# A change to a kernel

A Trainium2 kernel in raw Bass. Each change is traced through the code before it is run; then its result is given, and at the end why.

## The inputs

From the reference program:

~~~python
D_MODEL = 1024
BATCH = 1
SEQ = 512
DEPTH = 1
CHUNK = 64
POOL_WIDTH = D_MODEL // 2
POOL_GROUPS = 4
POOL_GROUP_DIM = POOL_WIDTH // POOL_GROUPS
POOL_WINDOWS = (2, 4, 8, 16)
CONV_WIDTH = D_MODEL // 2
CONV_K = 31
D_FF = 4 * D_MODEL
IN_COLS = POOL_WIDTH + 2 * CONV_WIDTH + 2 * D_MODEL
EPS = 1e-6
DEPTH_2 = 2
N_A_LAYERS = DEPTH_2 // 2
N_B_LAYERS = DEPTH_2 - N_A_LAYERS
A_HEADS = 8
A_DK = 128
A_DV = 128
A_CONV = 4
A_CHUNK = 64
A_QK = A_HEADS * A_DK
A_V = A_HEADS * A_DV
A_IN = 2 * A_QK + 2 * A_V + 2 * A_HEADS
B_HEADS = 16
B_KV_HEADS = 4
B_GROUP = B_HEADS // B_KV_HEADS
B_DH = 64
B_WINDOW = 128
B_BLOCK = 128
FFN_DIM = 2816
FFN_CONV = 3
_drawn_inputs = setup_inputs
def setup_inputs(seed=0):
    out = dict(first_inputs(seed))
    for name, value in second_inputs(seed + 1).items():
        if name != "x":
            out[name + "_2"] = value
    return out
def setup_inputs(seed=0):
    import zlib
    import numpy as np
    out = dict(_drawn_inputs(seed))
    spreads = {}
    factors = {'conv_ln_b': 5.376,
     'a_onorm_2': 3.128,
     'kv_norm_2': 4.917,
     'kv_b_2': 5.575,
     'b_norm_2': 8.0,
     'b_b_q_2': 8.0,
     'b_b_o_2': 14.699,
     'f_conv_b_2': 4.492,
     'b_sinks_2': 8.0}
    for name, (base, spread) in spreads.items():
        noise = np.random.default_rng([zlib.crc32(name.encode()), seed]).standard_normal(out[name].shape)
        drawn = base * np.exp(spread * noise) if base else spread * noise
        out[name] = __import__('jax').numpy.asarray(drawn.astype(out[name].dtype))
    for name, factor in factors.items():
        out[name] = (out[name] * factor).astype(out[name].dtype)
    return out
~~~

## The kernel

This version passes the check below. Parts that the changes do not touch are left out, as marked.

~~~python
from contextlib import ExitStack
import numpy as np
import concourse.bass as bass
from concourse import mybir
from concourse.alu_op_type import AluOpType as ALU
ACT = mybir.ActivationFunctionType
F32 = mybir.dt.float32
F32R = mybir.dt.float32r
P = 128
T = 512
NCH = T // P
D = 1024
# ... lines 13 to 60 left out
def build(nc, io):
    with ExitStack() as ctx:
# ... lines 63 to 88 left out
        def S(name):
            name = shared(name)[0]
            if name not in sems:
                sems[name] = ctx.enter_context(nc.semaphore(name))
            return sems[name]
# ... lines 94 to 114 left out
        ps = [ctx.enter_context(nc.psum_tensor(f"ps{b}", [P, 512], F32)) for b in range(8)]
# ... lines 116 to 176 left out
        def blocks(pe, bank, s, pair, first, n, at=0, wait=None):
# ... lines 178 to 186 left out
        def part_blocks(pe, bank, s, pair, first, end, total=KT, wait=None):
# ... lines 188 to 254 left out
        def open_late(pe, r, pair, tag, spare, late=2):
            wait = pair_wait(tag)(pe)
            for s in range(3):
# ... lines 258 to 260 left out
                elif s == 2:
# ... lines 262 to 284 left out
        def square(act, tag, m, src, scale=1.0):
            if m > 1:
                act.wait_ge(S(tag + "_ss"), count(tag + "_ss", max(1, m - 2)))
            nc.scalar.activation(tile(SQ, m % 2), src, ACT.Square, scale=scale).then_inc(S(tag + "_sq"), 1)
# ... lines 289 to 322 left out
        def spread(pe, src, bank):
            for c in range(NCH):
                last = pe.transpose(ps[bank][:, c * P:(c + 1) * P], src[:, c:c + 1].broadcast_to([P, P]), ident)
# ... lines 326 to 331 left out
        def norm_pe(pe, tag, n=KT, bank=2):
            sums_last(pe, tag, n, bank)
            pe.wait_ge(S(tag + "_rt"), count(tag + "_rt", 1))
            spread(pe, tok[:, NCH:2 * NCH], bank + 1).then_inc(S(tag + "_row"), 1)
        def norm_row(act, tag, bank=2):
            act.wait_ge(S(tag + "_row"), count(tag + "_row", 1))
            nc.scalar.activation(R[:], ps[bank + 1][:], ACT.Copy).then_inc(S(tag + "_R"), 1)
        def pair_wait(tag):
            def wait(pe):
                def at(k):
                    pe.wait_ge(S(tag + "_hi"), count(tag + "_hi", k + 1))
                    pe.wait_ge(S(tag + "_lo"), count(tag + "_lo", k + 1))
                return at
            return wait
        def x_loaded(eng, m):
            eng.wait_ge(S(f"x_in{m // 2}"), 16)
        o = 0
        yo = 0
        def carve_y(n):
            nonlocal yo
            yo += n
            assert yo <= KT * T
            return Y[:, yo - n:yo]
        AU = [carve(T + APAD + 1) for _ in range(2)]
        AC = [carve(T) for _ in range(2)]
        AT = [carve(T) for _ in range(2)]
        KQ = carve(2 * T)
        KQv = KQ.rearrange("p (c n t) -> p c n t", c=NCH, n=2)
        VT, GT = carve(T), carve(T)
        KG, KD, VR = carve(T), carve(T), carve(T)
        DT, EG, QD = carve(T), carve(T), carve(T)
        LA = carve_y(2 * T)
        LAv = LA.rearrange("p (c n t) -> p c n t", c=NCH, n=2)
        XB, WT = carve_y(T), carve_y(T)
        TC, TTC, TTF = carve_y(NCH * 64), carve_y(NCH * 64), carve_y(T)
        VN = [carve_y(P) for _ in range(2)]
        ST = [carve_y(P) for _ in range(2)]
        O2 = carve_y(T)
        HC = HEADS * NCH
        BA = carve(NCH * 16)
        BAv = BA.rearrange("p (c n) -> p n c", c=NCH)
        BETA, G, NGC, EGC, EGL, EKD, Z1, Z2 = (carve(HC) for _ in range(8))
        NEA = carve(HEADS)
        TK = carve(32)
        SUMK, SUMQ, SUMO = carve(NCH), carve(NCH), carve(NCH)
        GROW = carve(P)
        SQO = carve(T)
        gc_rows = nc.dram_tensor("gc_rows", (HEADS, T), F32, kind="Internal").ap()
        assert o <= NSCR
        def v3(ap):
            return ap.rearrange("p (c t) -> p c t", c=NCH)
        def over_tokens(ap):
            return ap.unsqueeze(2).broadcast_to([P, NCH, P])
        def over_chunks(ap):
            return ap.unsqueeze(1).broadcast_to([P, NCH, P])
        ZEROS = 11
        PER = dict(d_c0=3, d_tap=9, d_th=4, d_qkv=3, d_gate=1, d_sq=8, d_tr=2, d_trv=1, d_gb=16,
                   d_gram=1, d_s1=4, d_sq_eps=1, d_sqk=1, d_mask=1, d_dt=4, d_eg=1, d_la=8, d_tt=14, d_t=2, d_ptr=2,
                   d_px=12, d_x=16, d_pt=12, d_ttr=10, d_ttc=12, d_pw=2, d_wt=2, d_pv=4, d_vn=4,
                   d_po=1, d_ps=3, d_s=3, d_osq=4, d_oms=1, d_orow=1, d_o1=1, d_ro=1, d_o2=1, o_hi=1, o_lo=1)
        def head_count(h):
            def at(name, k):
                return count(name, h * PER[name] + k)
            return at
        def chunk(ap, c):
            return ap[:, c * P:(c + 1) * P]
        def square64(ap, c, b):
            return ap[64 * b:64 * b + 64, c * 64:c * 64 + 64]
        def pair64(ap, i):
            return ap[:, i * P:(i + 1) * P]
        def diagonal(ap, c, b):
            return ap[64 * b:64 * b + 64, c * P + 64 * b:c * P + 64 * b + 64]
        def tt_of(c):
            return chunk(TTF, c)
        def two(ap):
            return ap.rearrange("p (c t) -> p c t", c=2)
        def columns(ap, l, bit):
            return ap.rearrange("p (b two w) -> p b two w", two=2, w=2 ** l)[:, :, bit, :]
        def level(l):
            return cst[:, C_LVL + l * P:C_LVL + l * P + 64]
        ident64 = level(6)
        def twice(ap):
            return ap.unsqueeze(1).broadcast_to([P, 2, 64])
        def transposed64(pe, out, src, c):
            for b in range(2):
                last = pe.matmul(square64(out, c % 2, b), square64(src, c, b), ident64[64 * b:64 * b + 64, :],
                                 start=True, stop=True)
            return last
        def o_wait(pe):
            def at(k):
                pe.wait_ge(S("o_hi"), count("o_hi", k + 1))
                pe.wait_ge(S("o_lo"), count("o_lo", k + 1))
            return at
        def token_major_kq(pe, at):
            pe.wait_ge(S("d_qkv"), at("d_qkv", 2))
            for n in range(2):
                for c in range(NCH):
                    last = pe.transpose(chunk(ps[5 - n], c), KQv[:, c, n, :], ident)
                last.then_inc(S("d_tr"), 1)
        def delta_pe(pe, h, more):
            at = head_count(h)
            r = rnd(U_DELTA, h + 1)
            def out_part(s, first, end):
                if first == 0:
                    pe.wait_ge(S(f"w_hi{s}"), count(f"w_hi{s}", rnd(U_AOUT, 0) + 1))
                    pe.wait_ge(S(f"w_lo{s}"), count(f"w_lo{s}", rnd(U_AOUT, 0) + 1))
                    if s < 2:
                        pe.wait_ge(S(f"evac{s + 2}"), count(f"evac{s + 2}", rnd(U_AOUT, 0)))
                if first < KT - 1:
                    part_blocks(pe, open_bank(s, 4), s, pairB, first, min(end, KT - 1), wait=o_wait(pe))
            def part(s, first, n):
                if not more:
                    if s < 2:
                        out_part(s, first, first + n)
                    return
                if first == 0:
                    unit_wait(pe, r, s)
                last = part_blocks(pe, s % 2, s, pairA, first, first + n)
                if first + n == KT:
                    last.then_inc(S(f"unit_done{s}"), 1)
            def fill(l):
                if l < 5:
                    part(1, 2 * (l - 1), 2)
                else:
                    part(2, 2 * (l - 5), 2)
            pe.wait_ge(S("d_sq"), at("d_sq", 2 * NCH))
            for c in range(NCH):
                last = pe.matmul(ps[4 - c // 2][:, (c % 2) * 256:(c % 2 + 1) * 256], KQv[:, c, 0, :],
                                 KQ[:, c * 256:(c + 1) * 256], start=True, stop=True)
            last.then_inc(S("d_gram"), 1)
            part(0, 0, 3)
            pe.wait_ge(S("d_qkv"), at("d_qkv", 3))
            pe.wait_ge(S("d_o2"), at("d_o2", 0))
            for c in range(NCH):
                last = pe.transpose(chunk(ps[7], c), chunk(VT, c), ident)
            last.then_inc(S("d_trv"), 1)
            pe.wait_ge(S("zeros"), count("zeros", ZEROS))
            for i in range(2):
                pe.wait_ge(S("d_tt"), at("d_tt", i + 1))
                for c in (2 * i, 2 * i + 1):
# ... lines 472 to 478 stand in the diff
                        if i:
                            pe.wait_ge(S("d_la"), at("d_la", 6))
# ... lines 481 to 487 stand in the diff
                                                 square64(TC, c, b), start=True, stop=True)
                        else:
                            last = pe.matmul(square64(ps[4 + i], c % 2, 1), LAv[0:64, c, 0, 64:P],
                                             square64(TC, c, 0), start=True, stop=True)
                    last.then_inc(S("d_px"), 1)
                    if l > 1:
                        for c in (2 * i, 2 * i + 1):
                            last = transposed64(pe, ps[6 + i], TC, c)
                        last.then_inc(S("d_ttr"), 1)
                fill(l)
                for i in range(2):
                    pe.wait_ge(S("d_x"), at("d_x", 2 * l + 3 + i))
# ... lines 500 to 511 stand in the diff
                        else:
                            last = pe.matmul(square64(ps[6 + i], c % 2, 0), square64(XB, 4 + c, 1),
                                             diagonal(TTF, c, 1), start=True, stop=True)
                    last.then_inc(S("d_pt"), 1)
            for i in range(2):
                pe.wait_ge(S("d_tt"), at("d_tt", 13 + i))
                if i == 0:
                    pe.matmul(chunk(ps[3], 0), tt_of(0), chunk(VR, 0), start=True, stop=True).then_inc(S("d_pv"), 1)
                for c in (2 * i, 2 * i + 1):
                    last = pe.matmul(chunk(ps[4 + i], c % 2), chunk(KG, c), tt_of(c), start=True, stop=True)
                last.then_inc(S("d_pw"), 1)
            for c in range(NCH):
                val = ps[3 + 4 * (c % 2)][:, 0:P]
                if c:
                    pe.wait_ge(S("d_wt"), at("d_wt", c // 2 + 1))
                    pe.wait_ge(S("d_s"), at("d_s", c))
                    pe.matmul(val, chunk(WT, c), ST[c % 2], start=False, stop=True).then_inc(S("d_pv"), 1)
                    pe.matmul(chunk(ps[6], c), chunk(QD, c), ST[c % 2], start=True, stop=False)
                if c < NCH - 1:
                    pe.matmul(ps[3 + 4 * ((c + 1) % 2)][:, 0:P], tt_of(c + 1), chunk(VR, c + 1), start=True, stop=False)
                pe.wait_ge(S("d_vn"), at("d_vn", c + 1))
                if c < NCH - 1:
                    pe.matmul(ps[2][:, (c % 2 + 1) * P:(c % 2 + 2) * P], chunk(KD, c), VN[c % 2],
                              start=True, stop=True).then_inc(S("d_ps"), 1)
                if more:
                    part(2, 4 + c, 1)
                elif c:
                    if c == 1:
                        pe.wait_ge(S("d_wt"), at("d_wt", 2))
                    out_part(2, 2 * (c - 1), 2 * c)
                last = pe.matmul(chunk(ps[6], c), LAv[:, c, 1, :], VN[c % 2], start=c == 0, stop=True)
            last.then_inc(S("d_po"), 1)
            if more:
                part(3, 0, 3)
                token_major_kq(pe, head_count(h + 1))
                part(3, 3, 3)
            else:
                out_part(2, 6, KT - 1)
                out_part(3, 0, 5)
            pe.wait_ge(S("d_o1"), at("d_o1", 1))
            for c in range(NCH):
                last = pe.transpose(chunk(ps[7], c), chunk(KG, c), ident)
            last.then_inc(S("d_ro"), 1)
            if more:
                part(3, 6, 2)
            else:
                out_part(3, 5, KT - 1)
        def head_col(ap, h, c=0, n=1):
            return ap[:, bass.ds(h * NCH + c, n)]
        def conv_c0(act, h, k):
            act.wait_ge(S(f"evac{k}"), count(f"evac{k}", rnd(U_DELTA, h) + 1))
            nc.scalar.activation(AC[k % 2], AU[k % 2][:, APAD:APAD + T], ACT.Copy,
                                 scale=half[:, bass.ds(8 + (k * 8 + h) * 4 + 3, 1)]).then_inc(S("d_c0"), 1)
        def conv_tanh(act, h, k):
            at = head_count(h)
            if k < 3:
                act.wait_ge(S("d_tap"), at("d_tap", 3 * (k + 1)))
            else:
                act.wait_ge(S(f"evac{k}"), count(f"evac{k}", rnd(U_DELTA, h) + 1))
            nc.scalar.activation(AT[k % 2], AC[k % 2], ACT.Tanh).then_inc(S("d_th"), 1)
        def conv_act(act, h, k):
            if k < 3:
                conv_c0(act, h, k)
            conv_tanh(act, h, k)
        def token_squares(act, at, name, ready, n, bank, sums, squares):
            act.wait_ge(S(ready), at(ready, n))
            for c in range(NCH):
                nc.scalar.activation(chunk(squares, c), chunk(ps[bank], c), ACT.Square,
                                     accum_out=sums[:, c:c + 1]).then_inc(S(name), 1)
        def kq_squares(act, at):
            token_squares(act, at, "d_sq", "d_tr", 1, 5, SUMK, tile(SQ, 0))
            token_squares(act, at, "d_sq", "d_tr", 2, 4, SUMQ, tile(SQ, 1))
        def decay_start(act, h):
            act.wait_ge(S("d_gb"), head_count(h)("d_gb", 16))
            nc.scalar.activation(EG, DT, ACT.Exp).then_inc(S("d_eg"), 1)
        def decay_end(act, h):
            act.wait_ge(S("d_mask"), head_count(h)("d_mask", 1))
            for c in range(NCH):
                nc.scalar.activation(chunk(DT, c), chunk(DT, c), ACT.Exp, bias=head_col(NGC, h, c))\
                    .then_inc(S("d_dt"), 1)
        def delta_act(act, h, more):
            at = head_count(h)
            a = nc.scalar
            r = rnd(U_DELTA, h + 1)
            for i in range(2):
                act.wait_ge(S("d_ptr"), at("d_ptr", i + 1))
                a.activation(pair64(TC, i), ps[4 - i][:, 0:P], ACT.Copy).then_inc(S("d_t"), 1)
# ... lines 599 to 602 left out
            for l in range(1, 6):
                for i in range(2):
                    n = 2 * (l - 1) + i + 1
                    act.wait_ge(S("d_ttr"), at("d_ttr", n))
                    if l < 5:
                        a.activation(pair64(TTC, i), ps[6 + i][:, 0:P], ACT.Copy).then_inc(S("d_ttc"), 1)
                    else:
                        for b in range(2):
                            half_ = slice(64 * b, 64 * b + 64)
                            a.activation(two(TTF[:, 2 * i * P:2 * (i + 1) * P])[half_, :, half_],
                                         two(ps[6 + i][:, 0:P])[half_], ACT.Copy).then_inc(S("d_ttc"), 1)
                if more:
                    if l == 1:
                        conv_c0(act, h + 1, 0)
                    elif l == 2:
                        ahead(act, split_hi, r, 1)
                    elif l == 3:
                        act.wait_ge(S("d_la"), at("d_la", 8))
                        decay_start(act, h + 1)
                    elif l == 4:
# ... lines 623 to 646 left out
        def conv_dve(dve, h, k, step, bank=None):
# ... lines 648 to 651 left out
            elif step < 4:
# ... lines 653 to 669 left out
        def delta_dve(dve, h, more):
# ... lines 671 to 689 left out
            for c in range(NCH):
                dve.wait_ge(S("d_dt"), at("d_dt", c + 1))
                g = ps[4 - c // 2][:, (c % 2) * 256:(c % 2 + 1) * 256].rearrange("p (n t) -> p n t", n=2)
                v.scalar_tensor_tensor(out=LAv[:, c, :, :], in0=g, scalar=TK[:, 16 + c:17 + c],
                                       in1=chunk(DT, c).unsqueeze(1).broadcast_to([P, 2, P]),
                                       op0=ALU.mult, op1=ALU.mult).then_inc(S("d_la"), 1)
                if c % 2:
                    i = c // 2
                    x = two(pair64(XB, i))
                    dve.wait_ge(S("d_la"), at("d_la", c + 1))
                    for b in range(2):
                        half_ = slice(64 * b, 64 * b + 64)
                        v.tensor_tensor(x[half_], LAv[half_, 2 * i:2 * i + 2, 0, half_],
                                        twice(level(0))[half_], ALU.mult).then_inc(S("d_x"), 1)
                    dve.wait_ge(S("d_x"), at("d_x", 2 * i + 2))
                    v.tensor_tensor(two(pair64(TTC, i)), twice(ident64), x, ALU.subtract).then_inc(S("d_tt"), 1)
# ... lines 706 to 714 left out
            for l in range(1, 7):
                for i in range(2):
                    dve.wait_ge(S("d_px"), at("d_px", 2 * l - 1 + i))
                    if l < 6:
                        v.tensor_tensor(two(pair64(XB, i)), two(ps[4 + i][:, 0:P]), twice(level(l)), ALU.mult)\
                            .then_inc(S("d_x"), 1)
                    else:
                        v.tensor_copy(pair64(XB, 2 + i)[64:P], ps[4 + i][64:P, 0:P]).then_inc(S("d_x"), 1)
# ... lines 723 to 727 left out
                elif l == 2:
                    split(0)
                elif l == 3:
                    v.tensor_tensor(v3(QD), KQv[:, :, 1, :], v3(EG), ALU.mult).then_inc(S("d_la"), 1)
                    conv(0, 1)
                elif l == 4:
# ... lines 734 to 737 left out
                elif l == 5:
# ... lines 739 to 743 left out
                for i in range(2):
                    dve.wait_ge(S("d_pt"), at("d_pt", 2 * l - 1 + i))
                    if l < 6:
                        t = columns(pair64(TC, i), l, 0)
                        v.tensor_tensor(t, t, columns(ps[6 + i][:, 0:P], l, 0), ALU.subtract).then_inc(S("d_tt"), 1)
                    else:
                        v.tensor_scalar(two(TTF[:, 2 * i * P:2 * (i + 1) * P])[0:64, :, 64:P],
                                        two(ps[6 + i][:, 0:P])[0:64], -1.0, None, ALU.mult).then_inc(S("d_tt"), 1)
            for c in range(NCH):
# ... lines 753 to 765 left out
                elif c == 1:
                    dve.wait_ge(S("d_la"), at("d_la", 8))
                    conv(0, 4)
                elif c == 2:
# ... lines 770 to 816 left out
        def residual_act(act, base, tag, g, pair, end=False, opened=False):
            for i in range(2):
                for k in range(SLOTS):
# ... lines 820 to 822 left out
                    elif not (end and m >= KT - LEAD or opened and m < SLOTS):
# ... lines 824 to 1311 left out
        def second_block_dve(dve):
# ... lines 1313 to 1315 left out
            v.memset(TTF, 0.0).then_inc(S("zeros"), 1)
            levels = cst[64:P, C_LVL:C_LVL + 6 * P].rearrange("p (l b t) -> p l b t", l=6, b=2)
            v.tensor_copy(levels[:, :, 0, :], levels[:, :, 1, :]).then_inc(S("zeros"), 1)
            for b in range(2):
                half_ = slice(64 * b, 64 * b + 64)
                v.tensor_copy(ident64[half_], ident[half_, half_]).then_inc(S("zeros"), 1)
# ... lines 1322 to 1515 left out
        def _(act):
# ... lines 1517 to 1557 left out
            for i in range(4):
                for k in range(SLOTS):
# ... lines 1560 to 1565 left out
                    elif i > 1 and k == 0:
# ... lines 1567 to 1848 left out
        def _(pool):
# ... lines 1850 to 1857 left out
            for g, window in enumerate(POOL_WINDOWS):
# ... lines 1859 to 1861 left out
                src, shift = u, 1
                while shift < window:
# ... lines 1864 to 1867 left out
                    g_.tensor_tensor(dst[:, lo:UPW], src[:, lo:UPW], src[:, lo - shift:UPW - shift], ALU.add)\
                        .then_inc(S("pool_step"), 1)
                    step += 1
                    src, shift = dst, 2 * shift
                pool.wait_ge(S("pool_step"), count("pool_step", step))
                dst = PAB[step % 2]
                g_.tensor_scalar(dst[:, 16:UPW], src[:, 16:UPW], 1.0 / window, 0.0, ALU.mult, ALU.add)\
# ... lines 1875 to 1878 left out
                g_.tensor_tensor(dst[:, 16:32], src[:, 16:32], inv, ALU.mult).then_inc(S("pool_step"), 1)
# ... lines 1880 to 1895 left out
            def lo_part(tag, m, src, dst, ready=None):
                pool.wait_ge(S(tag + "_hi"), count(tag + "_hi", ready if ready is not None else m + 1))
                g_.tensor_tensor(tile(dst[1], m), src, tile(dst[0], m).bitcast(F32), ALU.subtract)\
# ... lines 1899 to 1917 left out
    at = [0]
# ... lines 1919 to 2004 left out
    row = np.concatenate([inp["a_A_log_2"][0], inp["a_dt_bias_2"][0], inp["b_sinks_2"][0][heads], -slopes[heads]])
# ... lines 2006 to 2023 left out
~~~

## The check

Each version is built for the chip and then run in the instruction-level simulator with its race detector on. The run must end, and the outputs must be finite and agree with the reference within bounds. A version can fail by a data race, a semaphore race, a deadlock, NaN or inf, wrong values, a read of memory that it has not written, or a refusal by the build. The simulator fills memory that was never written with NaN and refuses most reads of bytes that still belong to an earlier tile. The race detector takes semaphore waits and drains, with what follows from them, as order. Queue order serves between TensorE's matmuls and transposes, except in the row-tile case below; on another engine it does not order a compute instruction's write after an earlier compute instruction's read, whatever the distance. It also counts as data races, when nothing orders them, two engines on one PSUM bank and 32-partition quadrant, reads included; two matmuls from different row tiles of one tiling mode into one bank and quadrant; and two Pool instructions in which different Q7 cores both read or both write the same 16 partitions, the cores being counted from each operand's start partition. A wait on an engine's compute instruction covers its earlier compute instructions. Most reads of SBUF or PSUM bytes last written under another tensor's name are refused, padding included.

## Change 1, to the kernel above

~~~diff
--- before.py
+++ after.py
@@ -472,7 +472,41 @@
                     last = transposed64(pe, ps[4 - i], TTC, c)
                 last.then_inc(S("d_ptr"), 1)
                 part(0, 5 if i else 3, 3 if i else 2)
+            def crossed_level(l):
+                for i in range(2):
+                    pe.wait_ge(S("d_tt"), at("d_tt", 2 * (l - 1) + i + 1))
+                for n in range(2):
+                    for b in range(2):
+                        for i in range(2):
+                            c = 2 * i + n
+                            last = pe.matmul(square64(ps[4 + i], n, b ^ i),
+                                             LAv[64 * b:64 * b + 64, c, 0, 64 * b:64 * b + 64],
+                                             square64(TC, c, b), start=True, stop=True)
+                            if n and b:
+                                last.then_inc(S("d_px"), 1)
+                for n in range(2):
+                    for b in range(2):
+                        for i in range(2):
+                            last = pe.matmul(square64(ps[6 + i], n, b ^ i), square64(TC, 2 * i + n, b),
+                                             ident64[64 * b:64 * b + 64, :], start=True, stop=True)
+                            if n and b:
+                                last.then_inc(S("d_ttr"), 1)
+                fill(l)
+                for i in range(2):
+                    pe.wait_ge(S("d_x"), at("d_x", 2 * l + 3 + i))
+                    pe.wait_ge(S("d_ttc"), at("d_ttc", 2 * (l - 2) + i + 1))
+                for n in range(2):
+                    for b in range(2):
+                        for i in range(2):
+                            c = 2 * i + n
+                            last = pe.matmul(columns(square64(ps[6 + i], n, b), l, 0), square64(TTC, c, b ^ i),
+                                             columns(square64(XB, c, b ^ i), l, 0), start=True, stop=True)
+                            if n and b:
+                                last.then_inc(S("d_pt"), 1)
             for l in range(1, 7):
+                if 1 < l < 6:
+                    crossed_level(l)
+                    continue
                 for i in range(2):
                     if l == 1:
                         pe.wait_ge(S("d_t"), at("d_t", i + 1))
@@ -481,7 +515,7 @@
                     else:
                         pe.wait_ge(S("d_tt"), at("d_tt", 2 * (l - 1) + i + 1))
                     for c in (2 * i, 2 * i + 1):
-                        if l < 6:
+                        if l == 1:
                             for b in range(2):
                                 last = pe.matmul(square64(ps[4 + i], c % 2, b),
                                                  LAv[64 * b:64 * b + 64, c, 0, 64 * b:64 * b + 64],
@@ -500,12 +534,10 @@
                     if l == 1:
                         pe.wait_ge(S("d_la"), at("d_la", 6 + i))
                         pe.wait_ge(S("d_o1"), at("d_o1", 0))
-                    elif l < 6:
-                        pe.wait_ge(S("d_ttc"), at("d_ttc", 2 * (l - 2) + i + 1))
                     else:
                         pe.wait_ge(S("d_ttc"), at("d_ttc", 8 + 2 * (i + 1)))
                     for c in (2 * i, 2 * i + 1):
-                        if l < 6:
+                        if l == 1:
                             for b in range(2):
                                 last = pe.matmul(columns(square64(ps[6 + i], c % 2, b), l, 0), square64(TTC, c, b),
                                                  columns(square64(XB, c, b), l, 0), start=True, stop=True)
~~~

### Trace

1. The diff by hunk.
   - Hunk 1 adds `crossed_level(l)` for l = 2..5. It touches ps[4..7], LAv, TC, TTC, XB and ident64, waits on d_tt, d_x and d_ttc, and increments d_px, d_ttr and d_pt. Output halves become `b ^ i` in the first two passes, and operand halves become `b ^ i` in the third.
   - Hunk 2 narrows the d_px branch from `l < 6` to `l == 1`.
   - Hunk 3 drops the `elif l < 6` d_ttc wait and narrows the d_pt branch to `l == 1`.
   - The ACT and DVE code is unchanged.

2. Product placement. For i=0, `b ^ i` = b and nothing moves. For i=1, c is 2 or 3. Block b=0 reads LAv[0:64] and TC[0:64] and writes ps[5] partitions 64-127. Block b=1 reads partitions 64-127 and writes ps[5] partitions 0-63. DVE then runs `v.tensor_tensor(two(pair64(XB, i)), two(ps[4 + i][:, 0:P]), twice(level(l)), ALU.mult)` over all 128 partitions, so XB half `b ^ i` holds block b.

3. Does the mask still fit a block sitting in the other half? `levels[:, :, 0, :]` on partitions 64-127 is filled from `levels[:, :, 1, :]` for l = 0..5. Each half thus holds the mask of its own diagonal block. The name C_LVL and the `2 ** l` column grouping suggest a pattern of period 2^(l+1), which divides 64 for l ≤ 5, making both halves equal. The constant's construction is left out, so this equality is inferred. The same `columns(..., l, 0)` is used for both blocks, which supports it.

4. Transpose placement. The second pass writes block b of TC, transposed, to ps[6+i] half `b ^ i`. ACT copies `ps[6 + i][:, 0:P]` into pair64(TTC, i), for ACT l = 1..4, which are PE l = 2..5. TTC half `b ^ i` therefore holds block b, the same half as XB. The identity operand is `ident64[64 * b:...]`, on the same partitions as TC's block, so both operands share row tile b.

5. The third pass takes TTC and XB at `b ^ i` and writes ps[6+i] half b. DVE subtracts this from TC in place, where block b lives at half b. The two swaps cancel and the values match the earlier form. Column counts match: `columns` gives 32 elements on both sides (l=2: 8 groups of 4; l=5: 1 group of 32).

6. Row tiles within a level. ps[4] and ps[6] half p come from row tile p. In ps[5], half 0 comes from row tile 1 and half 1 from row tile 0. In ps[7], pass two maps b to 1-b, and pass three has row tile `b ^ 1` and output b, the same map. No bank and quadrant sees two row tiles inside l = 2..5. The tiles (0,64) and (64,0) are legal 64-wide positions; the Trainium skill says the row comes from the operands' start partition and the column from the output's, at 0/32/64/96.

7. Transition l=1 to l=2. The l=1 product writes ps[5] half 0 from row tile 0; at l=2 row tile 1 writes it. In between, PE waits for `at("d_x", 2 * l + 3 + i)` = 5 and 6, which DVE gives after reading ps[4] and ps[5]. For ps[7], the l=1 d_pt matmuls use row tile p. The l=2 transposes follow `d_tt` 3 and 4, given after DVE waited on d_pt 2 and read ps[7]. Both are ordered through semaphores.

8. Transition l=5 to l=6. Level 6 transposes put row tile b back on ps[7] half b. The wait is `at("d_tt", 2 * (l - 1) + i + 1)` = 12 for i=1, after DVE read the level-5 result. The level-6 product puts row tile 0 on ps[4] half 1, last written by row tile 1. The level-5 waits for d_x 13 and 14 separate them. The last d_pt pass writes half 0 from row tile 1 after `d_ttc` 10 and 12, so ACT has read the transposes first.

9. Could a consumer start while PE still writes its bank? In each pass the final pair is (n=1, b=1, i=0) and then i=1. The i=0 increment therefore leaves only one matmul outstanding, into ps[5] or ps[7]. DVE reads ps[4] or ps[6], and ACT reads ps[6]. These are different banks. The increment covers earlier matmuls, since the Trainium skill says matmuls start and complete in program order.

10. Overwrites. XB pair i is rewritten after d_px of level l, which follows level l-1's d_pt matmuls on PE. TTC is rewritten after d_ttr, likewise later. Before pass three overwrites ps[6+i], PE waits `d_ttc` 2*(l-2)+i+1: at l=2 these are 1 and 2, at l=3 3 and 4, at l=5 7 and 8. ACT's counts agree.

11. Increment counts. d_px: 2 at l=1, 8 crossed, 2 at l=6, total 12 = PER. d_ttr: 8 crossed plus 2, total 10. d_pt: 2+8+2 = 12. Each is raised i=0 first, matching `2 * l - 1 + i` on DVE and n on ACT.

12. Do the joined waits close a cycle? PE now needs both d_tt before any product. DVE raises both in one loop gated only by the two d_pt values, already issued. Before pass three PE needs both d_x and both d_ttc. DVE gives both d_x before its between-level work, and ACT gives both d_ttc before its `if more` work. `fill(l)` still stands after the transposes and before the d_x waits. No new dependency on later work appears.

13. Accumulation bits. Every matmul added has `start=True, stop=True`, and none is resumed, so clearing bits across a bank's quadrants harms nothing. The open groups of `fill` in the more case use ps[s % 2], banks 0 and 1. The bank chosen by `open_bank` is left out, but its call position is unchanged.

14. Removed branches. Level 1 keeps its d_la and d_o1 waits. The `else` arms now serve only l=6, with the same d_ttc count and operands. The `if l > 1` transposes remain for l=6, and `continue` prevents repeats for 2..5. The mapping inside `shared(name)` is left out. Only the order of d_px against d_ttr changed, and no printed wait depends on that order.

15. Weighing. No fault follows from the printed lines. The riskiest new access is the row-tile swap on ps[5] and ps[7] at l=2, closed by the d_x 5/6 and d_tt 3/4 waits. The remaining exposure is the mask equality and the unseen semaphore sharing. The forecast is that this version passes.

Verdict before the run: it passes the check (chance of passing: 88 in 100).

### Result

The version passed the check. It also gave the right result on a Trainium2 chip.

## Why change 1 passed

A near version failed with a data race:

~~~text
PsumBankConflict: PSUM bank conflict (core 0): PE WRITE(ps4) and the earlier PE WRITE(ps4) both use PSUM bank 4, partitions 64-95, and nothing orders them: the earlier instruction is PE instruction #2879 and engine PE is only synchronized with PE instructions through #2873. PSUM collision: two Tensor Engine matmuls from different row tiles (stationary operands at SBUF partitions 0 and 64, tiling mode 64x64) write the same PSUM bank quadrant (partitions 64-127 and 64-127) without ordering. The PE array runs different row tiles of one tiling mode concurrently; on trn2 this is NRT error 1004 (PSUM_COLLISION) at 4 or more fp32 columns per matmul and silently wrong sums at 1-2 columns.
[cut]
~~~

From that version to this one:

~~~diff
--- before.py
+++ after.py
@@ -413,11 +413,8 @@
         def twice(ap):
             return ap.unsqueeze(1).broadcast_to([P, 2, 64])
-        def crossed(l, c, b):
-            return b ^ (c % 2) if 1 < l < 6 else b
-        def transposed64(pe, out, src, i, l):
+        def transposed64(pe, out, src, c):
             for b in range(2):
-                for c in (2 * i, 2 * i + 1):
-                    last = pe.matmul(square64(out, c % 2, crossed(l, c, b)), square64(src, c, b),
-                                     ident64[64 * b:64 * b + 64, :], start=True, stop=True)
+                last = pe.matmul(square64(out, c % 2, b), square64(src, c, b), ident64[64 * b:64 * b + 64, :],
+                                 start=True, stop=True)
             return last
         def o_wait(pe):
@@ -472,7 +469,43 @@
             for i in range(2):
                 pe.wait_ge(S("d_tt"), at("d_tt", i + 1))
-                transposed64(pe, ps[4 - i], TTC, i, 0).then_inc(S("d_ptr"), 1)
+                for c in (2 * i, 2 * i + 1):
+                    last = transposed64(pe, ps[4 - i], TTC, c)
+                last.then_inc(S("d_ptr"), 1)
                 part(0, 5 if i else 3, 3 if i else 2)
+            def crossed_level(l):
+                for i in range(2):
+                    pe.wait_ge(S("d_tt"), at("d_tt", 2 * (l - 1) + i + 1))
+                for n in range(2):
+                    for b in range(2):
+                        for i in range(2):
+                            c = 2 * i + n
+                            last = pe.matmul(square64(ps[4 + i], n, b ^ i),
+                                             LAv[64 * b:64 * b + 64, c, 0, 64 * b:64 * b + 64],
+                                             square64(TC, c, b), start=True, stop=True)
+                            if n and b:
+                                last.then_inc(S("d_px"), 1)
+                for n in range(2):
+                    for b in range(2):
+                        for i in range(2):
+                            last = pe.matmul(square64(ps[6 + i], n, b ^ i), square64(TC, 2 * i + n, b),
+                                             ident64[64 * b:64 * b + 64, :], start=True, stop=True)
+                            if n and b:
+                                last.then_inc(S("d_ttr"), 1)
+                fill(l)
+                for i in range(2):
+                    pe.wait_ge(S("d_x"), at("d_x", 2 * l + 3 + i))
+                    pe.wait_ge(S("d_ttc"), at("d_ttc", 2 * (l - 2) + i + 1))
+                for n in range(2):
+                    for b in range(2):
+                        for i in range(2):
+                            c = 2 * i + n
+                            last = pe.matmul(columns(square64(ps[6 + i], n, b), l, 0), square64(TTC, c, b ^ i),
+                                             columns(square64(XB, c, b ^ i), l, 0), start=True, stop=True)
+                            if n and b:
+                                last.then_inc(S("d_pt"), 1)
             for l in range(1, 7):
+                if 1 < l < 6:
+                    crossed_level(l)
+                    continue
                 for i in range(2):
                     if l == 1:
@@ -482,16 +515,18 @@
                     else:
                         pe.wait_ge(S("d_tt"), at("d_tt", 2 * (l - 1) + i + 1))
-                    for b in range(2 if l < 6 else 1):
-                        for c in (2 * i, 2 * i + 1):
-                            if l < 6:
-                                last = pe.matmul(square64(ps[4 + i], c % 2, crossed(l, c, b)),
+                    for c in (2 * i, 2 * i + 1):
+                        if l == 1:
+                            for b in range(2):
+                                last = pe.matmul(square64(ps[4 + i], c % 2, b),
                                                  LAv[64 * b:64 * b + 64, c, 0, 64 * b:64 * b + 64],
                                                  square64(TC, c, b), start=True, stop=True)
-                            else:
-                                last = pe.matmul(square64(ps[4 + i], c % 2, 1), LAv[0:64, c, 0, 64:P],
-                                                 square64(TC, c, 0), start=True, stop=True)
+                        else:
+                            last = pe.matmul(square64(ps[4 + i], c % 2, 1), LAv[0:64, c, 0, 64:P],
+                                             square64(TC, c, 0), start=True, stop=True)
                     last.then_inc(S("d_px"), 1)
                     if l > 1:
-                        transposed64(pe, ps[6 + i], TC, i, l).then_inc(S("d_ttr"), 1)
+                        for c in (2 * i, 2 * i + 1):
+                            last = transposed64(pe, ps[6 + i], TC, c)
+                        last.then_inc(S("d_ttr"), 1)
                 fill(l)
                 for i in range(2):
@@ -500,18 +535,14 @@
                         pe.wait_ge(S("d_la"), at("d_la", 6 + i))
                         pe.wait_ge(S("d_o1"), at("d_o1", 0))
-                    elif l < 6:
-                        pe.wait_ge(S("d_ttc"), at("d_ttc", 2 * (l - 2) + i + 1))
                     else:
                         pe.wait_ge(S("d_ttc"), at("d_ttc", 8 + 2 * (i + 1)))
-                    for b in range(2 if l < 6 else 1):
-                        for c in (2 * i, 2 * i + 1):
-                            at_half = crossed(l, c, b)
-                            if l < 6:
-                                last = pe.matmul(columns(square64(ps[6 + i], c % 2, b), l, 0),
-                                                 square64(TTC, c, at_half),
-                                                 columns(square64(XB, c, at_half), l, 0), start=True, stop=True)
-                            else:
-                                last = pe.matmul(square64(ps[6 + i], c % 2, 0), square64(XB, 4 + c, 1),
-                                                 diagonal(TTF, c, 1), start=True, stop=True)
+                    for c in (2 * i, 2 * i + 1):
+                        if l == 1:
+                            for b in range(2):
+                                last = pe.matmul(columns(square64(ps[6 + i], c % 2, b), l, 0), square64(TTC, c, b),
+                                                 columns(square64(XB, c, b), l, 0), start=True, stop=True)
+                        else:
+                            last = pe.matmul(square64(ps[6 + i], c % 2, 0), square64(XB, 4 + c, 1),
+                                             diagonal(TTF, c, 1), start=True, stop=True)
                     last.then_inc(S("d_pt"), 1)
             for i in range(2):
~~~

In the TensorE matmuls the stationary operand's start partition picks the row tile. By the message and the Trainium skill's PSUM page, two row tiles of one tiling mode may not write one bank and quadrant unordered, and queue order does not serve there.

The swap could most easily break this inside one bank. Here it depends on `i`, which also picks the bank: `square64(ps[4 + i], n, b ^ i)`. So in levels 2 to 5 ps[4] half p is always written from row tile p, and ps[5] half p from row tile 1-p. The transposes and the `b ^ i` operands of the third pass keep the same maps for ps[6] and ps[7]. Where the map changes between levels, the d_x or d_tt wait comes first.

The near version swapped by chunk parity: `b ^ (c % 2) if 1 < l < 6 else b`. Both parities share a bank. In ps[4], c=1 with b=0 writes half 1 from partitions 0-63, and the next matmul, c=0 with b=1, writes half 1 from partitions 64-127, with no wait between. The message names bank 4, stationary partitions 0 and 64, and outputs 64-127 twice, so this is the likely pair. The differing columns did not help, since the rule counts bank and quadrant.

The trace in hindsight. The forecast was right. Step 6 decided it, by following each bank's halves to one row tile through all three passes; steps 7 and 8 covered the level boundaries. Step 3 inferred the equality of the two mask halves from names, since the constant is left out; the passing values support it for these inputs. Steps 13 and 14 left `open_bank` and `shared(name)` unseen; the simulator run met no fault there. The chip run gave the right result as well, which supports the swapped 64-wide tile positions of step 6.

To carry over. When a change moves matmul outputs between partition halves, list for each PSUM bank and quadrant which row tile (start partition of the stationary operand) writes it, and require a wait or an explicit drain wherever that row tile changes between matmuls of one tiling mode, even if the columns differ.
